# A change to a kernel

A Trainium2 kernel in raw Bass. Each change is traced through the code before it is run; then its result is given, and at the end why.

## The inputs

From the reference program:

~~~python
D_MODEL = 1024
BATCH = 1
SEQ = 512
DEPTH = 1
N_HEADS = 8
HEAD_DIM = 64
ATTN_WIDTH = N_HEADS * HEAD_DIM
KV_RANK = 128
IDX_HEADS = 8
IDX_DIM = 64
TOPK_MAX = 256
Q_BLOCK = 128
CHUNK = 128
GMLP_GROUPS = 4
GMLP_GROUP_DIM = 128
GMLP_WIDTH = GMLP_GROUPS * GMLP_GROUP_DIM
NUM_BUCKETS = 32
MAX_DISTANCE = 128
N_GROUPS = 4
EXPERTS_PER_GROUP = 8
N_EXPERTS = N_GROUPS * EXPERTS_PER_GROUP
TOP_K_INNER = 2
D_FF_EXPERT = 256
EPS = 1e-6
IN_SIZES = (ATTN_WIDTH, KV_RANK, IDX_HEADS * IDX_DIM, IDX_DIM, IDX_HEADS, GMLP_WIDTH, GMLP_WIDTH, D_MODEL, D_MODEL)
IN_COLS = ATTN_WIDTH + KV_RANK + IDX_HEADS * IDX_DIM + IDX_DIM + IDX_HEADS + 2 * GMLP_WIDTH + 2 * D_MODEL
DEPTH_2 = 2
N_HEADS_2 = 16
ATTN_WIDTH_2 = N_HEADS_2 * HEAD_DIM
DILATED_PATTERNS = ((128, 1), (512, 4), (2048, 16))
N_GROUPS_2 = len(DILATED_PATTERNS)
FOX_Q_BLOCK = 128
ROT_DIM = HEAD_DIM // 4
ROPE_THETA = 500000.0
D_FF = -(-8 * D_MODEL // (3 * 256)) * 256
RMS_EPS = 1e-6
NEG_INF = -1e30
def setup_inputs(seed=0):
    out = dict(first_inputs(seed))
    for name, value in second_inputs(seed + 1).items():
        if name != "x":
            out[name + "_2"] = value
    return out
def setup_inputs(seed=0):
    import zlib
    import numpy as np
    out = dict(_drawn_inputs(seed))
    spreads = {}
    factors = {'kv_norm_g': 4.367,
     'ln_v_g': 8.0,
     'ln_v_b': 5.228,
     'b_spatial': 8.0,
     'norm1_g': 3.17,
     'router_expert_b': 2.69,
     'final_norm_g': 4.301,
     'a_norm_2': 8.0,
     'b_norm_2': 6.675,
     'final_norm_2': 7.146,
     'ffn_norm_2': 5.805}
    for name, (base, spread) in spreads.items():
        noise = np.random.default_rng([zlib.crc32(name.encode()), seed]).standard_normal(out[name].shape)
        drawn = base * np.exp(spread * noise) if base else spread * noise
        out[name] = __import__('jax').numpy.asarray(drawn.astype(out[name].dtype))
    for name, factor in factors.items():
        out[name] = (out[name] * factor).astype(out[name].dtype)
    return out
~~~

## The kernel

This version passes the check below. Parts that the changes do not touch are left out, as marked.

~~~python
import concourse.bass as bass
from concourse import mybir
from contextlib import ExitStack
F32 = mybir.dt.float32
F32R = mybir.dt.float32r
I32 = mybir.dt.int32
ALU = mybir.AluOpType
ACT = mybir.ActivationFunctionType
AXX = mybir.AxisListType.X
P = 128
T = 512
NT = T // P
D = 1024
KD = D // P
HALF = 512
HH = 8
# ... lines 17 to 23 left out
TOPK = 128
# ... lines 25 to 47 left out
B_PROJ = 17
B_WOUT = 21
B_DIL = 25
B_AOUT = 61
B_FFN = [65, 115]
B_FOX = 99
# ... lines 54 to 57 left out
FF_BLOCK = [0, 12, 24]
QUAD = 4
NORM_IN, NORM_MOE, NORM_A, NORM_F0, NORM_B, NORM_F1 = range(6)
def two_blocks_kernel(nc, a):
    ctx = ExitStack()
    def at(name, kb, shape, dt=F32):
        return nc.alloc_sbuf_tensor_at(name, shape, dt, offset=int((kb + 16) * 1024))
    X = at("X", 1, [P, NT, D])
# ... lines 66 to 111 left out
    h_high = at("h_high", 77, [P, KD, T], F32R)
    h_low = at("h_low", 93, [P, KD, T], F32R)
    AR = 109
# ... lines 115 to 117 left out
    qiT = at("qiT", AR + 8, [P, 4, T])
    PT = at("PT", AR + 94, [P, 2, T])
    bs_b = at("bs_b", AR + 61, [P, 4, P])
    uT = at("uT", AR + 16, [P, 4, T])
# ... lines 122 to 129 stand in the diff
    lnb = at("lnb", AR + 50, [P, HALF])
    ws_raw = at("ws_raw", AR + 52, [P, 4, P])
    relb = at("relb", AR + 54, [32, HH])
    relb_wide = at("relb_wide", AR + 54.25, [32, HH, P])
    onehot = at("onehot", AR + 58.5, [32, BAND])
    idx = at("idx", AR + 80, [P, NT, T])
    idx_r = at("idx_r", AR + 80, [P, NT, T], F32R)
    sc = at("sc", AR + 88, [P, 3, T])
    misc = at("misc", AR + 92, [P, NT, 256])
    ws_t = at("ws_t", AR + 96, [P, 4, P])
# ... lines 140 to 145 stand in the diff
    rt_raw = at("rt_raw", AR + 76, [P, KD, 36])
    rt_split = at("rt_split", AR + 77.25, [P, KD, 72], F32R)
    logit = at("logit", AR + 24, [P, NT, 36])
    r1 = at("r1", AR + 24.75, [P, NT, NE])
# ... lines 150 to 218 left out
    bank = [ctx.enter_context(nc.psum_tensor(f"bank{i}", [P, 512], F32)) for i in range(8)]
    G = bank[0:4]
    TB = bank[4:6]
    SB = bank[6:8]
# ... lines 223 to 226 left out
    def sem(name):
        return ctx.enter_context(nc.semaphore(name))
# ... lines 229 to 241 left out
    phase_done = sem("phase_done")
# ... lines 243 to 250 left out
    turn_free = sem("turn_free")
# ... lines 252 to 256 left out
    in_out = sem("in_out")
    misc_copied = sem("misc_copied")
    in_evac = sem("in_evac")
# ... lines 260 to 264 left out
    ix_relu = sem("ix_relu")
    ix_added = sem("ix_added")
    ln_var = sem("ln_var")
    ln_root = sem("ln_root")
    ln_done = sem("ln_done")
    bs_loaded = sem("bs_loaded")
# ... lines 271 to 276 stand in the diff
    at_scores = sem("at_scores")
    at_read = sem("at_read")
    at_max = sem("at_max")
    at_prob = sem("at_prob")
    at_turned = sem("at_turned")
    at_copied = sem("at_copied")
    at_out = sem("at_out")
    at_done = sem("at_done")
    x_again = sem("x_again")
    pj_out = sem("pj_out")
    pj_free = sem("pj_free")
    pj_sum = sem("pj_sum")
    pj_high = sem("pj_high")
    pj_low = sem("pj_low")
    wo_out = sem("wo_out")
    wo_free = sem("wo_free")
# ... lines 293 to 394 left out
    def order_of(v):
        return 1 if group_of(v) else 0
    def units_after(v):
# ... lines 398 to 403 stand in the diff
    GATE_ENDS = [KD * (i + 1) for i in range(8)]
    FOX_ENDS = [KD * (i + 1) for i in range(8)]
    OUT_ENDS = [4 * (i + 1) for i in range(8)] + [32 + 2 * (i + 1) for i in range(8)]
    AO_FILL = [("chunk", c) for c in range(4)] + [("first", h, t) for h in range(2) for t in range(NT)]
    AO_FILL.insert(10, ("tile", 0))
    AO_FILL += [("last", 0, 0), ("tile", 1), ("last", 1, 0), ("last", 0, 1), ("tile", 2), ("last", 1, 1),
                ("last", 0, 2), ("last", 1, 2), ("tile", 3), ("last", 0, 3), ("last", 1, 3)]
    AO_LENGTH = [4 if f[0] in ("first", "last") else 1 for f in AO_FILL]
    AO_ENDS = [sum(AO_LENGTH[:i + 1]) for i in range(len(AO_FILL))]
    AO_STEPS = [2, 2, 4, 4, 4, 4, 4, 4, 4, 3, 3, 3, 4, 4, 3, 3]
    def groups_after(steps, ends):
        done = [sum(steps[:u + 1]) for u in range(len(steps))] + [max(ends)]
# ... lines 416 to 421 left out
    def tokens(t, chunk, tile, order):
# ... lines 423 to 426 left out
    def _(sp):
# ... lines 428 to 434 left out
        def load_wide(n, w, k0, col):
            dst = shaped(raw, n % 2, 4)
            load(n, n % 2, [(dst[:, 2 * i:2 * i + 2, :],
                             by_k(w)[:, k0 + 2 * i:k0 + 2 * i + 2, col:col + 512]) for i in range(2)])
# ... lines 439 to 443 left out
        for t in range(NT):
            sp.dma_start(X[:, t, :], a["x"][0, t * P:(t + 1) * P, :]).then_inc(tile_loaded[t], 16)
# ... lines 446 to 458 left out
        sp.dma_start(w_uv[:, :], a["w_uv"][0].rearrange("r h d -> r (h d)")).then_inc(uk_loaded, 16)
        for i in range(2):
            load_tall(B_QI + i, w_in, 640 + 256 * i)
        for i in range(2):
            load_wide(B_V + i, w_in, 4 * i, 1736)
# ... lines 464 to 470 left out
        for h in range(HH):
            flat = d_band[h, P - 1:P - 1 + P * (BAND - 1)].rearrange("(p m) -> p m", m=BAND - 1)
            sp.dma_start(toep[:, h, :], flat[:, 0:T]).then_inc(toep_loaded, 16)
        with sp.Fori(0, 4) as i:
            for c in range(2):
                n = B_GATES + 2 * i + c
                slot = (B_GATES + c) % 2
                dst = shaped(raw, slot, 8)
                src = by_k(w_in)
# ... lines 480 to 494 stand in the diff
        def slot_of(j):
            return sp.value_load(slot_expert[0:1, bass.ds(j, 1)] if not isinstance(j, int)
                                 else slot_expert[0:1, j:j + 1], min_val=0, max_val=NE - 1)
# ... lines 498 to 505 left out
        sp.wait_ge(pj_out, 16)
# ... lines 507 to 511 left out
        sp.wait_ge(pj_low, 8)
# ... lines 513 to 522 left out
        sp.wait_ge(wo_out, 8)
# ... lines 524 to 554 left out
        sp.wait_ge(phase_done, 3 * 6)
# ... lines 556 to 590 left out
        for half in range(2):
# ... lines 592 to 596 left out
        def ffn_loads(l):
            w_gu, w_dn = by_k(a["ffn_w_gu_2"][l]), a["ffn_w_down_2"][l]
            for r, chunks in enumerate(FF_ROUNDS):
                n0 = B_FFN[l] + FF_BLOCK[r]
# ... lines 601 to 625 left out
        sp.wait_ge(phase_done, 3 * 11)
# ... lines 627 to 642 left out
        for kh in range(2):
# ... lines 644 to 652 left out
    def _(pe):
        def phase_mark():
            pe.drain().then_inc(phase_done, 1)
        def phase_end(k):
            phase_mark()
            pe.wait_ge(phase_done, 3 * k)
        def pass3(out, sta, mov, start, stop):
            pe.matmul(out, sta[0], mov[0], start=start, stop=False)
            pe.matmul(out, sta[0], mov[1], start=False, stop=False)
            return pe.matmul(out, sta[1], mov[0], start=False, stop=stop)
# ... lines 663 to 679 left out
        chunk = [0]
        def turn(tiles):
            m = chunk[0]
            chunk[0] += 1
            if m >= 2:
                pe.wait_ge(turn_free, m - 1)
            for t, src in enumerate(tiles):
                last = pe.transpose(TB[m % 2][:, t * P:(t + 1) * P], src, ident)
            last.then_inc(turned, 1)
        def turn_norm(r, product):
            pe.wait_ge(nm_rows, NT * (r + 1))
            first = chunk[0]
            for c in range(KD + 2):
                if c >= 2:
                    pe.wait_ge(turn_free, first + c - 1)
# ... lines 695 to 697 left out
        def by_rows(n, mov_k, act, k0, kn, outs, free, done, start, stop, order=0):
            block_ready(n)
            wh, wl = weights(n % 2, mov_k)
            for t in range(NT):
                if start and free is not None:
                    free(t)
                for k in range(kn):
                    sta = (tokens(act[0], k0 + k, t, order), tokens(act[1], k0 + k, t, order))
                    last = pass3(outs[t][:, :], sta, (wh[:, k, :], wl[:, k, :]), start and k == 0, stop and k == kn - 1)
                if stop:
                    last.then_inc(done, 1)
            if not stop:
                last.then_inc(block_used, 1)
# ... lines 711 to 714 left out
        def in_free(j):
            if 4 <= j < 8:
                pe.wait_ge(misc_copied, j - 3)
            elif j >= 8:
                pe.wait_ge(in_evac, j - 7)
        def tall(n, j0, before=None):
            block_ready(n)
            wh, wl = weights(n % 2, 8)
            for m in range(2):
# ... lines 724 to 730 left out
                if m == 0:
                    last.then_inc(in_out, 1)
            return last
        wh, wl = weights(0, 8)
        def misc_product(k):
            if k == 0:
                block_ready(B_MISC)
            for t in range(NT):
                last = pass3(G[t][:, 0:200], (tokens(h_high, k, t, 0), tokens(h_low, k, t, 0)),
                             (wh[:, k, 0:200], wl[:, k, 0:200]), k == 0, k == KD - 1)
                if k == KD - 1:
                    last.then_inc(in_out, 1)
# ... lines 743 to 751 left out
        for i in range(2):
            tall(B_Q + i, 4 + 2 * i, lambda m: bias_row(2 * i + m)).then_inc(in_out, 1)
# ... lines 754 to 756 left out
        for i in range(2):
            tall(B_QI + i, 8 + 2 * i, lambda m: bias_row(4 + 2 * i + m)).then_inc(in_out, 1)
        for kh in range(2):
            by_rows(B_V + kh, 4, hh, 4 * kh, 4, G, lambda t: in_free(12 + t), in_out, kh == 0, kh == 1)
        pe.wait_ge(turn_free, chunk[0])
        pe.wait_ge(in_evac, 8)
        pe.wait_ge(band_copied, 2 * HH)
        def index_scores(unit):
            qt, h = unit // HH + 1, unit % HH
            if unit >= 2:
                pe.wait_ge(ix_relu, unit - 1)
            rows = slice(DH * (h % 2), DH * (h % 2) + DH)
            pe.matmul(SB[unit % 2][:, 0:(qt + 1) * P], qiT[rows, h // 2, qt * P:(qt + 1) * P],
                      kiT[rows, 0:(qt + 1) * P], start=True, stop=True).then_inc(ix_scores, 1)
        unit = 0
        for i in range(4):
# ... lines 773 to 775 left out
            wh, wl = weights(n % 2, 8)
# ... lines 777 to 783 left out
            last.then_inc(in_out, 1)
        with pe.Fori(0, 2) as it:
            for c in range(2):
                n = B_GATES + c
                pe.wait_ge(low_done, 2 * it + n + 1)
                wh, wl = weights(n % 2, 8)
                for m in range(2):
                    j = 20 + 2 * c + m
                    pe.wait_ge(in_evac, 4 * it + j - 7)
                    for k in range(KD):
                        cc = slice(m * P, (m + 1) * P)
                        last = pass3(G[j % 4][:, :], (wh[:, k, cc], wl[:, k, cc]),
                                     (h_high[:, k, :], h_low[:, k, :]), k == 0, k == KD - 1)
                    last.then_inc(in_out, 1)
        phase_mark()
        pe.wait_ge(uk_loaded, 32)
        for m in range(4):
            pe.wait_ge(in_evac, 21 + m)
            pe.matmul(G[m][:, :], w_uk[:, m * P:(m + 1) * P], ckvT[:, :], start=True, stop=True)\
              .then_inc(kv_out, 1)
        pe.wait_ge(phase_done, 3)
        pe.wait_ge(ln_done, NT)
        for g in range(4):
            pe.wait_ge(kv_copied, g + 1)
            for c in range(NT):
# ... lines 809 to 817 stand in the diff
            units = NT * heads
            def scores(u):
                qt, h = divmod(u, heads)
                if u >= deep:
                    pe.wait_ge(at_max, base + u - deep + 1)
                rows = slice(DH * (h % 2), DH * (h % 2) + DH)
                pe.matmul(S3[u % deep][:, 0:(qt + 1) * P], q_[rows, h // 2, qt * P:(qt + 1) * P],
                          k_[rows, h // 2, 0:(qt + 1) * P], start=True, stop=False)
                cols, adds = mask(qt, h)
                pe.matmul(S3[u % deep][:, cols], ident_r[:, :], adds, start=False, stop=True).then_inc(at_scores, 1)
            def turn_probs(u):
                pe.wait_ge(at_prob, base + u + 1)
                if u >= deep:
                    pe.wait_ge(at_copied, base + u - deep + 1)
                for kt in range(u // heads + 1):
                    last = pe.transpose(T3[u % deep][:, kt * P:(kt + 1) * P],
                                        sc_[:, u % 3, kt * P:(kt + 1) * P], ident)
                last.then_inc(at_turned, 1)
            def times_values(u):
                qt, h = divmod(u, heads)
                pe.wait_ge(at_copied, base + u + 1)
                if h == 0 and qt >= 2:
                    pe.wait_ge(at_done, tile0 + qt - 1)
                for kt in range(qt + 1):
                    last = pe.matmul(G[qt % 2][:, h * DH:(h + 1) * DH], pt_[:, u % deep, kt * P:(kt + 1) * P],
                                     v_[:, kt, h * DH:(h + 1) * DH], start=(kt == 0), stop=(kt == qt))
                if h == heads - 1:
                    last.then_inc(at_out, 1)
            def unit(u):
                turn_probs(u)
                if u + deep < units:
                    scores(u + deep)
                if u >= 1:
                    times_values(u - 1)
            for u in range(deep):
                scores(u)
            for u in range(units):
                first = sum(each[:u])
                for step in steps[first:first + each[u]]:
                    step()
                unit(u)
            times_values(units - 1)
            return steps[sum(each):]
        pe.wait_ge(kv_copied, 8)
        pe.wait_ge(turn_free, chunk[0])
        pe.wait_ge(masks_made, 1)
        def late_gate(i, k):
# ... lines 865 to 870 stand in the diff
            cc = slice((i % 2) * P, (i % 2 + 1) * P)
            last = pass3(G[2 + i % 2][:, :], (wh[:, k, cc], wl[:, k, cc]),
                         (h_high[:, k, :], h_low[:, k, :]), k == 0, k == KD - 1)
            if k == KD - 1:
                last.then_inc(in_out, 1)
        def picked(qt, h):
            if h == 0:
                pe.wait_ge(ix_masked, qt + 1)
# ... lines 879 to 916 stand in the diff
        for t in range(NT + 1):
            if t < NT:
                pe.wait_ge(nm_rows, NT + t + 1)
                for g in range(2):
                    turn([xn[:, t, c * P:(c + 1) * P] for c in range(4 * g, 4 * g + 4)])
            if t == 0:
                keep_clock(4)
            if t:
                pe.wait_ge(turn_free, first + 2 * t)
# ... lines 926 to 928 left out
        keep_clock(8, TB[0])
        pe.wait_ge(rt_both, 1)
        for t in range(NT):
            for q in range(t + 1):
                pe.matmul(SB[0][:, t * NE:(t + 1) * NE], ones if q < t else cst[:, C_TRIS:C_TRIS + P],
                          both[:, q, :], start=(q == 0), stop=(q == t))
        for q in range(NT):
            last = pe.matmul(SB[1][:, 0:NE], ones, both[:, q, :], start=(q == 0), stop=(q == NT - 1))
# ... lines 937 to 954 left out
        def up(j, b, before):
            pe.wait_ge(m_xt, j + 1)
            pe.wait_ge(m_high, 2 * j + 2)
            for k in range(KD):
                if k == KD - 1 and before is not None:
                    pe.wait_ge(m_he, before + 1)
# ... lines 961 to 1006 left out
        def project(v, i, between=None):
            kind, q = divmod(i, 4)
            pair, kh = divmod(q, 2)
# ... lines 1010 to 1012 left out
            wh, wl = weights(n % 2, 4)
# ... lines 1014 to 1046 left out
        def first_two(c):
            if c % 4 == 0:
                block_ready(B_DIL + c // 4)
            wh, wl = weights((B_DIL + c // 4) % 2, 4)
# ... lines 1051 to 1056 left out
        def out_step(f, k):
# ... lines 1058 to 1070 left out
            else:
                half, t = what[1:]
                k0 = 0 if what[0] == "first" else 4
                if k == 0:
                    pe.wait_ge(ao_free, 4 if k0 == 0 else AO_FILL.index(("tile", t)) + 1)
                    block_ready(B_AOUT + k0 // 2 + half)
                wh, wl = weights((B_AOUT + k0 // 2 + half) % 2, 4)
# ... lines 1078 to 1167 left out
        def swiglu(l):
            for r, chunks in enumerate(FF_ROUNDS):
                n0 = B_FFN[l] + FF_BLOCK[r]
# ... lines 1171 to 1174 left out
                def first_block(k):
# ... lines 1176 to 1179 left out
                    wh, wl = weights(n0 % 2, 8)
                    for m in range(2):
                        cc = slice(m * P, (m + 1) * P)
# ... lines 1183 to 1186 left out
                def up(i, peeled):
                    for c in range(1 if peeled else 0, 2):
                        pe.wait_ge(low_done, n0 + c + 1 + 2 * i)
                        wh, wl = weights((n0 + c) % 2, 8)
                        if not peeled or f0:
                            pe.wait_ge(ff_mul, f0 + c - 1 + 2 * i)
                        for m in range(2):
                            cc = slice(m * P, (m + 1) * P)
# ... lines 1195 to 1219 left out
        def first_fox(k):
            if k == 0:
                block_ready(B_FOX)
            wh, wl = weights(B_FOX % 2, 8)
            for m in range(2):
                cc = slice(m * P, (m + 1) * P)
# ... lines 1226 to 1235 left out
        def project_fox(r, i, k):
# ... lines 1237 to 1242 left out
            wh, wl = weights(n % 2, 8)
            if kind < 2:
                cc = slice(m * P, (m + 1) * P)
# ... lines 1246 to 1252 left out
        def out_fox(g, i):
# ... lines 1254 to 1259 left out
            wh, wl = weights(n % 2, 4)
# ... lines 1261 to 1280 left out
        for r in range(4):
            pe.wait_ge(fo_evac, 8 * (r + 1))
            pe.wait_ge(turn_free, chunk[0])
# ... lines 1284 to 1294 left out
            pe.wait_ge(at_done, 28 + NT * (r + 1))
            pe.wait_ge(at_copied, 96 + 16 * (r + 1))
            for m in range(2):
                turn([fo_tok[:, t, m * P:(m + 1) * P] for t in range(NT)])
        for step in rest[len(rest) // 2:]:
            step()
        pe.wait_ge(turn_free, chunk[0])
# ... lines 1302 to 1310 left out
    def _(act):
        def phase_mark():
            act.drain().then_inc(phase_done, 1)
        def phase_end(k):
            phase_mark()
            act.wait_ge(phase_done, 3 * k)
        def split_high(n, slot, uses):
            act.wait_ge(raw_loaded[slot], 32 * uses)
            act.activation(w_high[:, slot, :], raw[:, slot, :], ACT.Copy).then_inc(high_done, 1)
# ... lines 1320 to 1326 left out
        def norm_tile(q, t, ready, count):
            act.wait_ge(ready, count)
            act.activation(xn[:, t, :], X[:, t, :], ACT.Square, accum_out=ss[:, t:t + 1]).then_inc(nm_squares, 1)
# ... lines 1330 to 1334 left out
        chunk = [0]
        def turned_high(dst, scale=None):
# ... lines 1337 to 1340 left out
            act.activation(dst, TB[m % 2][:, :], ACT.Copy, **kw).then_inc(turn_high, 1)
# ... lines 1342 to 1356 left out
        act.wait_ge(in_out, 4)
# ... lines 1358 to 1360 left out
        def take(j, dst, func, **kw):
            act.wait_ge(in_out, j + 1)
            act.activation(dst, G[j % 4][:, :], func, **kw).then_inc(in_evac, 1)
# ... lines 1364 to 1378 left out
        for i in range(4):
            for unit in range(6 * i, 6 * i + 6):
# ... lines 1381 to 1384 left out
                act.activation(sc[:, unit % 2, 0:k], SB[unit % 2][:, 0:k], ACT.Relu).then_inc(ix_relu, 1)
            take(16 + i, uT[:, i, :], ACT.Gelu_apprx_tanh)
# ... lines 1387 to 1390 left out
        with act.Fori(0, 2) as it:
            for c in range(2):
                for m in range(2):
                    j = 20 + 2 * c + m
                    act.wait_ge(in_out, 4 * it + j + 1)
                    act.activation(gates[:, bass.ds(4 * it + 2 * c + m, 1), :],
                                   G[j % 4][:, :].rearrange("p (o n) -> p o n", o=1), ACT.Sigmoid)\
                       .then_inc(in_evac, 1)
                n = B_GATES + c
                split_high(None, n % 2, (n + 2) // 2 + 1 + it)
        for m in range(4):
            act.wait_ge(kv_out, m + 1)
            act.activation(KT[:, m, :], G[m][:, :], ACT.Copy).then_inc(kv_copied, 1)
# ... lines 1404 to 1410 stand in the diff
                k = (u // heads + 1) * P
                act.wait_ge(at_turned, base + u + 1)
                act.activation(pt_[:, u % deep, 0:k], T3[u % deep][:, 0:k], ACT.Copy).then_inc(at_copied, 1)
            def unit(u):
                k = (u // heads + 1) * P
                act.wait_ge(at_max, base + u + 1)
                act.activation(sc_[:, u % 3, 0:k], sc_[:, u % 3, 0:k], ACT.Exp, bias=nmx[:, u:u + 1], scale=-1.0,
                               accum_out=rsum[:, u:u + 1]).then_inc(at_prob, 1)
                if u:
                    copy(u - 1)
            for u in range(NT * heads):
                unit(u)
                for i in groups[u]:
                    empty(i)
                    blocks(i)
            copy(NT * heads - 1)
            for i in groups[NT * heads]:
                empty(i)
                blocks(i)
        def take_gate(i):
            act.wait_ge(in_out, 28 + i + 1)
            act.activation(gates[:, 8 + i, :], G[2 + i % 2][:, :], ACT.Copy).then_inc(in_evac, 1)
# ... lines 1433 to 1445 stand in the diff
            if b % 2:
# ... lines 1447 to 1453 stand in the diff
            for half in range(2):
                half_read()
                if more or half == 0:
                    ahead(n0 + 2 * half)
                if half == 0:
                    act.wait_ge(out, 4)
                    ahead(n0 + 1)
            for t in range(NT):
                norm_tile(NT * r + t, t, free, NT + t + 1)
            if more:
                act.wait_ge(out, 8)
                ahead(n0 + 3)
        act.wait_ge(rt_loaded, 64)
        act.activation(rt_split[:, :, 0:36], rt_raw[:, :, :], ACT.Copy).then_inc(rt_high_done, 1)
        rows_ahead(B_WOUT, wo_out, wo_free, 1, False)
        for t in range(NT):
            for g in range(2):
                act.wait_ge(turned, chunk[0] + 1)
                act.activation(h_high[:, 4 * g:4 * g + 4, t * P:(t + 1) * P],
                               TB[chunk[0] % 2][:, :].rearrange("p (k n) -> p k n", k=4), ACT.Copy)\
# ... lines 1474 to 1484 left out
        def up_part(ring, b, q):
            act.activation(up_high[:, b, :, FE * q:FE * q + FE], ring[:, q, :].rearrange("p (k n) -> p k n", k=KD),
                           ACT.Copy).then_inc(m_high, 1)
# ... lines 1488 to 1498 left out
        def gate(j, b):
# ... lines 1500 to 1502 left out
            act.activation(lower[:, :], G[b][R:2 * R, :], ACT.Copy).then_inc(m_lower, 1)
# ... lines 1504 to 1544 left out
        def empty_pair(v, i):
            kind, q = divmod(i, 4)
            for t in (q - 1, q) if q % 2 else ():
# ... lines 1548 to 1550 left out
                act.activation(dst, G[2 + t % 2][:, :], ACT.Copy).then_inc(dl_evac, 1)
# ... lines 1552 to 1558 left out
        def after_group(f):
            what = AO_FILL[f]
            if what[0] == "chunk":
                act.wait_ge(ao_out, f + 1)
                act.activation(h_high[:, what[1], :], G[2 + f % 2][:, :], ACT.Copy).then_inc(ao_high, 1)
            elif what[0] == "tile":
                act.wait_ge(ao_out, f + 1)
                act.activation(h_high[:, 4:8, what[1] * P:what[1] * P + P],
                               G[2 + f % 2][:, :].rearrange("p (k n) -> p k n", k=4), ACT.Copy).then_inc(ao_high, 1)
# ... lines 1568 to 1574 left out
        for v in range(6):
# ... lines 1576 to 1581 left out
            def copy(u):
                act.wait_ge(at_turned, unit0 + u + 1)
                act.activation(dPT[:, u % 3, :], TB[u % 2][:, :], ACT.Copy).then_inc(at_copied, 1)
# ... lines 1585 to 1629 left out
            norm_tile(NT * 4 + t, t, ao_free, AO_FILL.index(("last", 1, t)) + 1)
# ... lines 1631 to 1635 left out
        def swiglu(l):
            for r, chunks in enumerate(FF_ROUNDS):
                n0 = B_FFN[l] + FF_BLOCK[r]
# ... lines 1639 to 1665 left out
        def empty_fox(r, i):
# ... lines 1667 to 1670 left out
            if kind == 0:
                act.activation(dst, G[2 + j % 2][:, :], ACT.Copy, scale=-SCALE).then_inc(fo_evac, 1)
            elif kind == 1:
                act.activation(dst, G[2 + j % 2][:, :], ACT.Copy).then_inc(fo_evac, 1)
            else:
                act.activation(dst, G[2 + j % 2][:, 0:QUAD * DH], ACT.Copy).then_inc(fo_evac, 1)
# ... lines 1677 to 1715 left out
    def _(dve):
        def phase_mark():
            dve.drain().then_inc(phase_done, 1)
        def phase_end(k):
            phase_mark()
            dve.wait_ge(phase_done, 3 * k)
        steps = [0]
        def step(ins):
            steps[0] += 1
            ins.then_inc(dve_step, 1)
            dve.wait_ge(dve_step, steps[0])
        def mul(out, x, y):
            return dve.tensor_tensor(out=out, in0=x, in1=y, op=ALU.mult)
        def add(out, x, y):
            return dve.tensor_tensor(out=out, in0=x, in1=y, op=ALU.add)
        def sub(out, x, y):
            return dve.tensor_tensor(out=out, in0=x, in1=y, op=ALU.subtract)
        chunk = [0]
        highs = [0]
        def turned_low(dst, high, scale=None):
            m = chunk[0]
            chunk[0] += 1
            highs[0] += 1
            dve.wait_ge(turn_high, highs[0])
            if scale is None:
                last = sub(dst, TB[m % 2][:, :], high.bitcast(F32))
            else:
                last = dve.scalar_tensor_tensor(out=dst, in0=TB[m % 2][:, :], scalar=scale,
                                                in1=high.bitcast(F32), op0=ALU.mult, op1=ALU.subtract)
            last.then_inc(turn_free, 1)
# ... lines 1746 to 1770 left out
        def bias_row(h):
            dve.wait_ge(band_psum, h + 1)
            dve.tensor_scalar(band[:, h, 0:T], SB[0][:, :], -1.0, None, ALU.mult).then_inc(band_copied, 1)
            dve.tensor_scalar(band[:, h, T:BAND], SB[1][:, 0:P], -1.0, None, ALU.mult).then_inc(band_copied, 1)
# ... lines 1775 to 1783 left out
        mul(ws_t[:, :, :], src[:, :].rearrange("p (g i) -> p g i", g=4),
            cst[:, C_TRI:C_TRI + P].unsqueeze(1).broadcast_to([P, 4, P])).then_inc(turn_free, 1)
# ... lines 1786 to 1790 left out
        for t in range(NT):
            dve.wait_ge(in_out, t + 1)
# ... lines 1793 to 1810 left out
        dve.tensor_scalar(ckvT[:, :], src[:, :], kvg[:, 0:1], None, ALU.mult).then_inc(turn_free, 1)
        src = turned_chunk()
        dve.tensor_copy(kiT[:, :], src[:, :]).then_inc(turn_free, 1)
# ... lines 1814 to 1816 left out
        for qt in range(1, NT):
            k = (qt + 1) * P
            for h in range(HH):
                dve.wait_ge(ix_relu, unit + 1)
# ... lines 1821 to 1832 left out
        dve.wait_ge(in_evac, 12)
        dve.wait_ge(ln_loaded, 32)
        step(dve.tensor_scalar(ln_mean[:, :], ln_sum[:, :], 1.0 / HALF, None, ALU.mult))
        step(sub(vtok[:, :, :], vtok[:, :, :], ln_mean[:, :].unsqueeze(2).broadcast_to([P, NT, HALF])))
        for t in range(NT):
            step(dve.tensor_tensor_reduce(sc[:, t % 2, :], vtok[:, t, :], vtok[:, t, :],
# ... lines 1839 to 1848 left out
        phase_mark()
        def pick_eight(qt, i):
            k = (qt + 1) * P
            if i == 0:
                step(add(idx[:, qt, qt * P:k], idx[:, qt, qt * P:k], causal))
            step(dve.max(max8[:, :], idx[:, qt, 0:k]))
            step(dve.match_replace(idx[:, qt, 0:k], max8[:, :], idx[:, qt, 0:k], TAKEN))
# ... lines 1856 to 1872 stand in the diff
                dve.wait_ge(at_out, tile0 + t + 1)
                step(dve.reciprocal(rinv[:, heads * t:heads * t + heads], rsum[:, heads * t:heads * t + heads]))
                mul(out[:, t, :].rearrange("p (h d) -> p h d", h=heads),
                    G[t % 2][:, 0:heads * DH].rearrange("p (h d) -> p h d", h=heads),
                    rinv[:, heads * t:heads * t + heads].unsqueeze(2).broadcast_to([P, heads, DH])).then_inc(at_done, 1)
            def unit(u):
                t, h = divmod(u, heads)
                k = (t + 1) * P
                dve.wait_ge(at_scores, base + u + 1)
                if u >= 3:
                    dve.wait_ge(at_turned, base + u - 2)
                dve.tensor_tensor_reduce(sc_[:, u % 3, 0:k], S3[u % deep][:, 0:k], bias(t, h, k), 1.0, -TAKEN,
                                         ALU.add, ALU.min, nmx[:, u:u + 1]).then_inc(at_max, 1)
                if h == 1 and t:
                    tile_end(t - 1)
            for u in range(NT * heads):
                unit(u)
                for i in groups[u] if groups else ():
                    between(i)
            tile_end(NT - 1)
# ... lines 1893 to 1917 stand in the diff
                for t in range(NT):
                    dve.wait_ge(out, 4 * half + t + 1)
                    x = X[:, t, 512 * half:512 * half + 512]
                    add(x, G[t][:, :], x).then_inc(free, 1)
# ... lines 1922 to 1924 left out
        dve.wait_ge(x_again, 16)
        dve.wait_ge(gw_loaded, 16)
        dve.wait_ge(rt_high_done, 1)
        sub(rt_split[:, :, 36:72], rt_raw[:, :, :], rt_split[:, :, 0:36].bitcast(F32)).then_inc(rt_low_done, 1)
        onto_x(wo_out, wo_free, 1, g_wide)
        for t in range(NT):
            for g in range(2):
# ... lines 1932 to 1934 left out
                sub(h_low[part], TB[chunk[0] % 2][:, :].rearrange("p (k n) -> p k n", k=4),
                    h_high[part].bitcast(F32)).then_inc(turn_free, 1)
                chunk[0] += 1
# ... lines 1938 to 1959 left out
        sub(el[:, :, 0:NG], groups, wide(0, NG)).then_inc(rt_exp_in, 1)
# ... lines 1961 to 1968 left out
        step(dve.scalar_tensor_tensor(out=el2[:, :, :], in0=oh[:, 0, :, :], scalar=NEG, in1=el[:, :, :],
                                      op0=ALU.mult, op1=ALU.add))
        first_max(oh[:, 1, :, :], el2[:, :, :], EPG, 4)
        sub(row(5), row(4), row(3)).then_inc(rt_e2_in, 1)
# ... lines 1973 to 2007 left out
        step(dve.scalar_tensor_tensor(out=starts, in0=starts, scalar=float(NE - 1), in1=slots,
                                      op0=ALU.add, op1=ALU.subtract))
        over, cut, own = rv[:, 0:2, :], rv[:, 3:5, :], rv[:, 6:8, :]
# ... lines 2011 to 2022 left out
        step(dve.scalar_tensor_tensor(out=row_of[:, :, :], in0=cut, scalar=float(-R), in1=posf[:, :, :],
                                      op0=ALU.mult, op1=ALU.add))
# ... lines 2025 to 2035 left out
        step(dve.tensor_tensor(out=slotf[:, :, :], in0=ends[0:1, :].unsqueeze(1).broadcast_to([1, SLOTS - NE, NE]),
                               in1=cst[0:1, C_SLOT:C_SLOT + SLOTS - NE].unsqueeze(2).broadcast_to([1, SLOTS - NE, NE]),
                               op=ALU.is_le))
        dve.wait_ge(rt_list, 1)
        dve.tensor_scalar(slot_rows[:, :], SB[0][0:R, 0:SLOTS], float(OOB), None, ALU.add).then_inc(rt_slots, 1)
# ... lines 2041 to 2057 left out
        def inner(j, b):
# ... lines 2059 to 2064 left out
            mul(he[:, :], sg[:, :], gated[:, FE:2 * FE]).then_inc(m_he, 1)
# ... lines 2066 to 2101 left out
        sub(w_low[:, B_DIL % 2, :], raw[:, B_DIL % 2, :], w_high[:, B_DIL % 2, :].bitcast(F32)).then_inc(low_done, 1)
# ... lines 2103 to 2381 left out
        def step(j, b):
            pool.wait_ge(m_turned, j + 1)
            gather(j + 2, b, 2 * j + 1)
            pool.wait_ge(m_y, j - 1)
            scatter(j - 3, 1 - b, 2 * j + 2)
# ... lines 2387 to 2477 left out
~~~

## The check

Each version is built for the chip and then run in the instruction-level simulator with its race detector on. The run must end, and the outputs must be finite and agree with the reference within bounds. A version can fail by a data race, a semaphore race, a deadlock, NaN or inf, wrong values, a read of memory that it has not written, or a refusal by the build. The simulator fills memory that was never written with NaN and refuses most reads of bytes that still belong to an earlier tile.

## Change 1, to the kernel above

~~~diff
--- before.py
+++ after.py
@@ -122,8 +122,9 @@
     vtok = at("vtok", AR + 24, [P, NT, HALF])
     KT = at("KT", AR + 8, [P, 4, T])
     V = at("V", AR + 24, [P, NT, HALF])
-    merged_high = at("merged_high", AR, [P, KD, T], F32R)
-    merged_low = at("merged_low", AR + 16, [P, KD, T], F32R)
+    merged_high = [at("merged_high0", AR, [P, 4, T], F32R), at("merged_high1", AR + 8, [P, 4, T], F32R)]
+    merged_low = [at("merged_low0", AR + 24, [P, 4, T], F32R), at("merged_low1", AR + 16, [P, 4, T], F32R)]
+    u_low = at("u_low", AR + 16, [P, 4, T], F32R)
     gates = at("gates", AR + 32, [P, 2 * KD, T])
     toep = at("toep", AR + 64, [P, HH, T])
     lng = at("lng", AR + 48, [P, HALF])
@@ -140,6 +141,7 @@
     o_tok = at("o_tok", 1, [P, NT, HALF])
     ckvT = at("ckvT", 9, [P, T])
     kiT = at("kiT", 11, [P, T])
+    u_high = at("u_high", 9, [P, 4, T], F32R)
     w_uk = at("w_uk_s", 13, [P, HALF])
     w_uv = at("w_uv_s", 15, [P, HALF])
     g_wide = at("g_wide", AR + 72, [P, D])
@@ -271,6 +273,9 @@
     ws_loaded = sem("ws_loaded")
     gm_out = sem("gm_out")
     gm_free = sem("gm_free")
+    gm_mul = sem("gm_mul")
+    gm_high = sem("gm_high")
+    late_sigmoid = sem("late_sigmoid")
     kv_out = sem("kv_out")
     kv_copied = sem("kv_copied")
     g_done = sem("g_done")
@@ -398,6 +403,9 @@
         return [0] + [2 if group_of(v) == 0 else 1] * 8
     QK_TURNS = [(0, 0), (1, 0), (0, 1), (1, 1), (0, 2), (1, 2), (0, 3), (1, 3)]
     TURNS_AFTER = {9: (0, 2), 10: (1, 2), 11: (1, 2)}
+    PJ_BANK = [[2, 3, 0, 1]] * 4
+    PICKS_AFTER = [2, 1, 2, 1, 2, 1, 2, 2, 1, 2] + [1, 1, 2] * 4 + [0, 0] + [1] * 4
+    PICKS = [list(range(sum(PICKS_AFTER[:u]), sum(PICKS_AFTER[:u + 1]))) for u in range(33)]
     GATE_STEPS = [2] * 32
     FOX_STEPS = [4] * 8 + [3] * 8
     OUT_STEPS = [3] * 8 + [2] * 8
@@ -480,15 +488,16 @@
                 load(n, slot, [(dst[:, 4 * k:4 * k + 4, :],
                                 src[:, 4 * k:4 * k + 4, bass.ds(2248 + 256 * c + 512 * i, 256)])
                                for k in range(2)])
-        load_wide(B_PROJ, a["w_proj_a"][0], 0, 0)
-        load_wide(B_PROJ + 1, a["w_proj_b"][0], 0, 0)
-        load_wide(B_PROJ + 2, a["w_proj_a"][0], 0, 512)
-        load_wide(B_PROJ + 3, a["w_proj_b"][0], 0, 512)
-        sp.wait_ge(phase_done, 3 * 2)
-        sp.dma_start(X[:, :, :], a["x"][0].rearrange("(t p) d -> p t d", p=P)).then_inc(x_again, 16)
+        load_wide(B_PROJ, a["w_proj_b"][0], 0, 0)
+        load_wide(B_PROJ + 1, a["w_proj_a"][0], 0, 0)
+        load_wide(B_PROJ + 2, a["w_proj_b"][0], 0, 512)
+        load_wide(B_PROJ + 3, a["w_proj_a"][0], 0, 512)
         for half in range(2):
             for i in range(2):
                 load_wide(B_WOUT + 2 * half + i, a["w_out"][0], 4 * i, 512 * half)
+            if half == 0:
+                sp.wait_ge(pj_out, 12)
+                sp.dma_start(X[:, :, :], a["x"][0].rearrange("(t p) d -> p t d", p=P)).then_inc(x_again, 16)
         def expert(w, e, inner):
             return a[w][0, bass.ds(e, 1), :, :].rearrange("o (p k) n -> p (o k) n", p=P) if inner == KD else \
                 a[w][0, bass.ds(e, 1), :, :].rearrange("o (k p) n -> p (o k) n", p=P)
@@ -809,9 +818,10 @@
                 last = pe.matmul(G[g][:, c * P:(c + 1) * P], vtok[:, c, g * P:(g + 1) * P], ws_t[:, g, :],
                                  start=True, stop=True)
             last.then_inc(gm_out, 1)
+        pe.wait_ge(turn_free, chunk[0])
+        pe.wait_ge(ix_relu, (NT - 1) * HH)
         for t in range(NT):
-            pe.wait_ge(gm_free, t + 1)
-            pe.matmul(G[t][:, :], ckvT[:, t * P:(t + 1) * P], w_uv[:, :], start=True, stop=True)\
+            pe.matmul((SB + TB)[t][:, :], ckvT[:, t * P:(t + 1) * P], w_uv[:, :], start=True, stop=True)\
               .then_inc(kv_out, 1)
         def attend(base, tile0, q_, k_, v_, sc_, pt_, mask, steps, each, heads=HH):
             deep = 2
@@ -865,6 +875,8 @@
             j, n = 28 + i, B_GATES + 4 + i // 2
             if k == 0 and i % 2 == 0:
                 block_ready(n)
+            if k == 0 and i < 2:
+                pe.wait_ge(gm_free, 3 + i)
             if k == 0 and i >= 2:
                 pe.wait_ge(in_evac, j - 5)
             wh, wl = weights(n % 2, 8)
@@ -879,38 +891,41 @@
             return slice(0, (qt + 1) * P), idx_r[:, qt, 0:(qt + 1) * P]
         attend(0, 0, qT, KT, V, sc, PT, picked,
                [lambda i=i, k=k: late_gate(i, k) for i in range(8) for k in range(KD)], GATE_STEPS)
-        pe.wait_ge(at_done, NT)
-        pe.wait_ge(at_copied, 32)
-        for m in range(4):
-            turn([o_tok[:, t, m * P:(m + 1) * P] for t in range(NT)])
-        pe.wait_ge(turn_free, chunk[0])
-        pe.wait_ge(g_done, 1)
-        phase_end(2)
+        pe.wait_ge(g_done, 4)
+        pe.wait_ge(in_evac, 32)
         for b in range(4):
             block_ready(B_PROJ + b)
             wh, wl = weights((B_PROJ + b) % 2, 4)
-            src0 = 0 if b % 2 == 0 else 4
+            if b == 1:
+                pe.wait_ge(turn_free, chunk[0])
             for m in range(4):
                 if b:
                     pe.wait_ge(pj_free, 4 * (b - 1) + m + 1)
+                elif m == 1:
+                    pe.wait_ge(at_done, NT)
                 for k in range(4):
                     cc = slice(m * P, (m + 1) * P)
-                    last = pass3(G[m][:, :], (wh[:, k, cc], wl[:, k, cc]),
-                                 (h_high[:, src0 + k, :], h_low[:, src0 + k, :]), k == 0, k == 3)
+                    mov = (u_high[:, k, :], u_low[:, k, :]) if b % 2 == 0 else (h_high[:, k, :], h_low[:, k, :])
+                    last = pass3(G[PJ_BANK[b][m]][:, :], (wh[:, k, cc], wl[:, k, cc]), mov, k == 0, k == 3)
                 last.then_inc(pj_out, 1)
+                if b == 0 and m < 2:
+                    pe.wait_ge(at_done, NT)
+                    pe.wait_ge(at_copied, 32)
+                    for c in (2 * m, 2 * m + 1):
+                        turn([o_tok[:, t, c * P:(c + 1) * P] for t in range(NT)])
         phase_mark()
-        def rows_out(n0, act, out, free, before=None):
-            for half in range(2):
-                for kh in range(2):
-                    if before and half == 0:
-                        before(kh)
-                    def wait_free(t):
-                        if half:
-                            pe.wait_ge(free, t + 1)
-                        elif before:
-                            pe.wait_ge(pj_free, 13 + t)
-                    by_rows(n0 + 2 * half + kh, 4, act, 4 * kh, 4, G, wait_free, out, kh == 0, kh == 1)
-        rows_out(B_WOUT, (merged_high, merged_low), wo_out, wo_free, lambda kh: pe.wait_ge(pj_low, 4 * kh + 4))
+        phase_mark()
+        for half in range(2):
+            for kh in range(2):
+                if half == 0:
+                    pe.wait_ge(pj_low, 4 * kh + 4)
+                def wait_free(t):
+                    if half:
+                        pe.wait_ge(wo_free, t + 1)
+                    else:
+                        pe.wait_ge(pj_free, 13 + PJ_BANK[3].index(t))
+                by_rows(B_WOUT + 2 * half + kh, 4, (merged_high[kh], merged_low[kh]), 0, 4, G, wait_free, wo_out,
+                        kh == 0, kh == 1)
         phase_mark()
         pe.wait_ge(rt_low_done, 1)
         first = chunk[0]
@@ -1404,7 +1419,7 @@
         phase_end(1)
         for t in range(NT):
             act.wait_ge(kv_out, 5 + t)
-            act.activation(V[:, t, :], G[t][:, :], ACT.Copy).then_inc(kv_copied, 1)
+            act.activation(V[:, t, :], (SB + TB)[t][:, :], ACT.Copy).then_inc(kv_copied, 1)
         def attend(base, sc_, pt_, groups, empty, blocks, heads=HH):
             deep = 2
             def copy(u):
@@ -1433,13 +1448,16 @@
         def gate_blocks(i):
             if i % 2:
                 ahead(B_GATES + 4 + i // 2)
+            if 2 <= i < 6:
+                act.wait_ge(gm_mul, i - 1)
+                act.activation(u_high[:, i - 2, :], uT[:, i - 2, :], ACT.Copy).then_inc(gm_high, 1)
         attend(0, sc, PT, groups_after(GATE_STEPS, GATE_ENDS), take_gate, gate_blocks)
         act.wait_ge(in_evac, 32)
-        for i in range(0, 8, 4):
-            act.activation(gates[:, 8 + i:12 + i, :], gates[:, 8 + i:12 + i, :], ACT.Sigmoid)
+        act.activation(gates[:, 8:12, :], gates[:, 8:12, :], ACT.Sigmoid).then_inc(late_sigmoid, 1)
         for m in range(4):
             turned_high(h_high[:, m, :])
-        phase_end(2)
+        act.activation(gates[:, 12:16, :], gates[:, 12:16, :], ACT.Sigmoid).then_inc(late_sigmoid, 1)
+        phase_mark()
         for b in range(4):
             act.wait_ge(pj_out, 4 * (b + 1))
             ahead(B_PROJ + b)
@@ -1447,7 +1465,7 @@
                 for m in range(4):
                     c = 4 * (b // 2) + m
                     act.wait_ge(pj_sum, c + 1)
-                    act.activation(merged_high[:, c, :], gates[:, c, :], ACT.Copy).then_inc(pj_high, 1)
+                    act.activation(merged_high[c // 4][:, c % 4, :], gates[:, c, :], ACT.Copy).then_inc(pj_high, 1)
         phase_mark()
         def rows_ahead(n0, out, free, r, more=True):
             root_table()
@@ -1856,17 +1874,19 @@
             if i == TOPK // 8 - 1:
                 dve.tensor_scalar(idx_r[:, qt, 0:k], idx[:, qt, 0:k], -2.0e38, -NEG, ALU.is_ge, ALU.mult)\
                    .then_inc(ix_masked, 1)
-        for qt in range(1, NT - 1):
-            for i in range(TOPK // 8):
-                pick_eight(qt, i)
+        for i in range(TOPK // 8):
+            pick_eight(1, i)
         dve.wait_ge(phase_done, 3 * 1)
         dve.wait_ge(bs_loaded, 16)
         for g in range(4):
             dve.wait_ge(gm_out, g + 1)
+            if g:
+                dve.wait_ge(gm_mul, g)
             add(sc[:, 0, :].rearrange("p (c i) -> p c i", c=NT), G[g][:, :].rearrange("p (c i) -> p c i", c=NT),
                 bs_b[:, g, :].unsqueeze(1).broadcast_to([P, NT, P])).then_inc(gm_free, 1)
             dve.wait_ge(gm_free, g + 1)
-            step(mul(uT[:, g, :], sc[:, 0, :], uT[:, g, :]))
+            mul(uT[:, g, :], sc[:, 0, :], uT[:, g, :]).then_inc(gm_mul, 1)
+        dve.wait_ge(gm_mul, 4)
         def attend(base, tile0, sc_, bias, out, groups=None, between=None, heads=HH):
             deep = 2
             def tile_end(t):
@@ -1893,25 +1913,36 @@
             for i in groups[NT * heads] if groups else ():
                 between(i)
         dve.wait_ge(toep_loaded, 16 * HH)
-        attend(0, 0, sc, lambda t, h, k: toep[:, h, T - k:T], o_tok,
-               [[u] if u < TOPK // 8 else [] for u in range(NT * HH + 1)], lambda i: pick_eight(NT - 1, i))
-        dve.wait_ge(in_out, 36)
-        step(dve.tensor_copy(h_high[:, 4:8, :], uT[:, :, :]))
-        sub(h_low[:, 4:8, :], uT[:, :, :], h_high[:, 4:8, :].bitcast(F32)).then_inc(g_done, 1)
-        for m in range(4):
-            turned_low(h_low[:, m, :], h_high[:, m, :])
-        phase_end(2)
+        def beside(i):
+            if i < 2 * TOPK // 8:
+                pick_eight(2 + i // (TOPK // 8), i % (TOPK // 8))
+            else:
+                g = i - 2 * TOPK // 8
+                dve.wait_ge(gm_high, g + 1)
+                sub(u_low[:, g, :], uT[:, g, :], u_high[:, g, :].bitcast(F32)).then_inc(g_done, 1)
+        attend(0, 0, sc, lambda t, h, k: toep[:, h, T - k:T], o_tok, PICKS, beside)
+        def merge(c):
+            dve.wait_ge(pj_free, 8 * (c // 4) + 4 + c % 4 + 1)
+            add(gates[:, c, :], gates[:, c, :], gates[:, KD + c, :]).then_inc(pj_sum, 1)
+            dve.wait_ge(pj_high, c + 1)
+            sub(merged_low[c // 4][:, c % 4, :], gates[:, c, :], merged_high[c // 4][:, c % 4, :].bitcast(F32))\
+               .then_inc(pj_low, 1)
         for b in range(4):
+            if b % 2 == 0:
+                dve.wait_ge(late_sigmoid, 1 + b // 2)
             for m in range(4):
                 c = 4 * (b // 2) + m
                 dve.wait_ge(pj_out, 4 * b + m + 1)
-                g = gates[:, c if b % 2 == 0 else KD + c, :]
-                mul(g, G[m][:, :], g).then_inc(pj_free, 1)
-                if b % 2:
-                    dve.wait_ge(pj_free, 4 * b + m + 1)
-                    add(gates[:, c, :], gates[:, c, :], g).then_inc(pj_sum, 1)
-                    dve.wait_ge(pj_high, c + 1)
-                    sub(merged_low[:, c, :], gates[:, c, :], merged_high[:, c, :].bitcast(F32)).then_inc(pj_low, 1)
+                g = gates[:, KD + c if b % 2 == 0 else c, :]
+                mul(g, G[PJ_BANK[b][m]][:, :], g).then_inc(pj_free, 1)
+                if b == 0 and m < 2:
+                    for i in (2 * m, 2 * m + 1):
+                        turned_low(h_low[:, i, :], h_high[:, i, :])
+                if b % 2 and m:
+                    merge(c - 1)
+            if b % 2:
+                merge(c)
+        phase_mark()
         phase_mark()
         def onto_x(out, free, r, wide=None):
             for half in range(2):
~~~

### Trace

1. The diff, hunk by hunk.
 - Buffers: `merged_high` and `merged_low` become pairs of 8 KiB halves: high0 AR..+8, high1 AR+8..16, low0 AR+24..32, low1 AR+16..24. New `u_low` is at AR+16, over `uT`. New `u_high` is at kb 9..17, over `ckvT`, `kiT`, `w_uk`, `w_uv` and the upper half of `X`.
 - Semaphores: `gm_mul`, `gm_high`, `late_sigmoid` are new. Tables: `PJ_BANK`, `PICKS`.
 - SP: `w_proj_b` now comes before `w_proj_a`; the `phase_done` 6 wait goes; the reload of `X` waits `pj_out` 12.
 - PE: V goes to SB and TB; `late_gate` waits `gm_free`; the turns move into projection block 0; `phase_end(2)` goes; output rows use the halves.
 - ACT: V evacuation follows the banks; `u_high` copies; a sigmoid in two parts; a mark without a wait.
 - DVE: the picks of tile 2 move into attention; `u_low` subs; `merge` lags by one.

2. V into SB/TB. Is either pair still being read? PE waits `turn_free, chunk[0]` and `ix_relu` 24. `band_copied` 16 was waited for earlier, so DVE's bias reads are done. ACT copies `(SB + TB)[t]` after `kv_out` 5+t. Attention then starts after `kv_copied` 8, so no score or probability turn can overwrite an unread V bank. V lands on `vtok`; the gMLP matmuls precede the V matmuls on PE, and the Trainium skill's TensorE page says MATMULs start and complete in program order, so `kv_out` 5 covers those reads.

3. The removed `gm_free` wait before V. G[2] and G[3]: `late_gate` i=0 waits `gm_free` 3, i=1 waits 4, matching banks 2 and 3. G[0] and G[1]: `times_values(0)` needs `at_copied` 1, hence `at_prob` 1, hence `at_max` 1, which DVE issues after its whole gMLP loop. The chain covers both banks. The old wait also protected `bs_b` (AR+61..63, gates 14 and 15): `take_gate(6)` follows ACT's `gm_mul` 4 in `gate_blocks(5)`.

4. gMLP loop on DVE. For g=1 the add into `sc[:, 0, :]` waits `gm_mul` 1, so the previous reader is finished; the mul waits `gm_free` 2. After g=3, `gm_mul` 4 is waited for before attention writes `sc`. The lost `step` is replaced one for one.

5. `u_high`. `gate_blocks(i)`, i=2..5, waits `gm_mul` 1..4 and writes chunk 0..3. Are old readers of kb 9..17 done? ACT has already waited `kv_out` 8, which follows on PE every index score (`kiT`), K product (`w_uk`) and V product (`ckvT`, `w_uv`). The sub writing `u_low[g]` over `uT[g]` waits `gm_high` g+1, so ACT has read it; it is an elementwise operation on identical addresses.

6. Picks. The first ten entries of `PICKS_AFTER` sum to 2+1+2+1+2+1+2+2+1+2=16: tile 2 is masked after unit 9. `[1, 1, 2] * 4` gives 16 over units 10..21: tile 3 is masked after unit 21. Units 22 and 23 have none; units 24..27 have the four subs. The total is 36, and index 32 is empty. Does PE starve? scores(16) is issued in PE unit 14 and needs `ix_masked` 3; scores(24) is issued in unit 22 and needs 4. DVE unit 21 needs scores(21), issued in unit 19, and `at_turned` 19, issued in unit 18. There is no cycle.
 Subs: with two steps per unit, gate i ends at unit 4i+3, so i=5 ends at 23. The last sub after unit 27 needs `gm_high` 4, which comes behind ACT's unit 23 and PE steps already issued.

7. Projection block 0 on PE. `g_done` 4 covers both u operands; `in_evac` 32 frees G[2] and G[3]. Banks run 2, 3, 0, 1; m=1 waits `at_done` 4 before G[0] and G[1] are reached. The turns wait `at_copied` 32, so TB is clear. With B earlier chunks, turns B+2 and B+3 wait `turn_free` B+1 and B+2. DVE supplies them after m=0 if it gets `late_sigmoid` 1 and `pj_out` 1. ACT issues that sigmoid before `turned_high`, and PE increments `pj_out` before the turns. The loop advances.
 Is `h_high` still being read by late gates? ACT's write waits for `turned`, later on PE than those matmuls. Block 1 waits `turn_free, chunk[0]`, covering `h_low` and, through `turn_high`, `h_high`.

8. Operands and gates. Even blocks are `w_proj_b` with u and gates 8..15; odd are `w_proj_a` with attention and gates 0..7. This is the old pairing in the other order. Block 0 uses 8..11 (`late_sigmoid` 1), block 2 uses 12..15 (2).

9. `merge(c)`. c=0 waits `pj_free` 5, which is block 1, m=0; c=4 waits 13; c=7 waits 16. ACT's high copy waits `pj_sum`, and the low sub waits `pj_high`. ACT first needs `pj_out` 8; PE reaches it with `pj_free` 4, all from block 0, so a DVE blocked in `merge(0)` does not stop it.
 Overwrites: low0 covers V and high0 covers `qT`, both read before any `pj_out`. low1 covers `u_low`; `merge(4)` runs after `pj_out` 14, past block 2's last read at 12. high1 covers the dead `KT`.

10. Output rows. Bank t was last used in block 3 at `PJ_BANK[3].index(t)`: t=0 waits 15, t=1 16, t=2 13, t=3 14. All are right. `by_rows` gets k0=0 with half kh, and `pj_low` 4 or 8 covers that half. The body of `tokens` is left out.

11. SP. Load 21 needs the split of 19 (after `pj_out` 4), 22 that of 20 (after 8), judged from the printed `ahead` pattern; its body is hidden. Neither waits on the reload of `X`. At `pj_out` 12 the last read of `u_high` is complete, and the reads of `o_tok` precede it on PE; their writers precede through `at_done` and `g_done`. `toep` is dead by then too, so later loads over it on this queue are ordered.

12. Phase counts. Each engine still marks the same total. Marks 2 and 3 of PE and DVE now come together, so a wait for 6 would be ambiguous; both `phase_end(2)` waits, ACT's and SP's are removed and none is printed. The Pool block is mostly left out. A wait for 9 or more sees the same sum as before.

13. Weighing. Every removed barrier-2 order has a replacement chain in print. The riskiest new access is `X` reloaded over `u_high` and `o_tok`, closed by `sp.wait_ge(pj_out, 12)`; next is `merged_low[1]` over `u_low`, closed by `pj_out` 14. The remaining doubt is a hidden use of phase 2. The forecast is a pass.

Verdict before the run: it passes the check (chance of passing: 83 in 100).

### Result

The version passed the check. It also gave the right result on a Trainium2 chip.

## Why change 1 passed

A near version deadlocked:

~~~text
DeadlockException: Deadlock detected!
simulate(): machine quiescent with 26 timeline(s) still parked — deadlock:
  core 0 I-11678: parked on SemWait { wait: SyncWait { sync_type: semaphore, id: 120, ant_name: Some("turned"), wait_mode: sem_ge_imm, wait_value: Some(12), wait_reg: None }, receive_overhead_ns: 8 }
  core 0 I-14043: parked on SemWait { wait: SyncWait { sync_type: semaphore, id: 160, ant_name: Some("pj_out"), wait_mode: sem_ge_imm, wait_value: Some(1), wait_reg: None }, receive_overhead_ns: 7 }
[cut]
~~~

From that version to this one:

~~~diff
--- before.py
+++ after.py
@@ -893,5 +893,5 @@
                [lambda i=i, k=k: late_gate(i, k) for i in range(8) for k in range(KD)], GATE_STEPS)
         pe.wait_ge(g_done, 4)
-        pe.wait_ge(in_evac, 36)
+        pe.wait_ge(in_evac, 32)
         for b in range(4):
             block_ready(B_PROJ + b)
~~~

PE's wait before the first projection block is where this version could most easily stop: `pe.wait_ge(in_evac, 32)`. The deciding rule comes from the code: a wait must not exceed the increments that reach its semaphore.

`in_free` shows that `in_evac` starts at product 4: product 8 reuses the bank of product 4 and waits for `j - 7`, which is 1. So product j brings the count to j - 3. The last late gate is j = 28 + 7 = 35, giving 32. `late_gate` agrees: it waits `j - 5`, the count after product j - 2.

The near version waited for 36. That is the total of `in_out`, which also counts the four misc products, and DVE's removed `dve.wait_ge(in_out, 36)` used it. `in_evac` stops at 32, so PE never starts block 0.

The message fits. DVE, likely, is parked on `pj_out` 1, and ACT, likely, on `turned` 12; PE issues both increments after that wait. DVE reaches `pj_out` 1 only past `late_sigmoid` 1, which ACT issues after its own `act.wait_ge(in_evac, 32)`, so 32 had been reached. PE's own parked line is cut.

The trace in hindsight. The forecast was right. Step 7 decided it: it took `in_evac` 32 as freeing G[2] and G[3] and walked block 0 until the loop of turns advanced. It did not add up 32; the count is products 4 to 35, which is 32. Step 9's claim that high0 covers `qT` rests on a left-out line, as do step 11's `ahead` pattern, step 10's `tokens` and part of step 12's phase waits. The simulator result settles the open doubt about a hidden use of phase 2 as far as its check goes, and the chip run gave the right result too.

To carry over. When a phase barrier is replaced by a wait on a running count, add up the increments of that exact semaphore: here `in_out` reaches 36 but `in_evac` only 32, because the four misc products never increment it.
